# A change to a kernel

A Trainium2 kernel in Tile. Each change is traced through the code before it is run; then its result is given, and at the end why.

## The inputs

From the reference program:

~~~python
D_MODEL = 1024
BATCH = 1
SEQ = 512
DEPTH = 1
CHUNK = 64
N_HEADS_A = 4
HEAD_DIM_A = 64
WIDTH_A = N_HEADS_A * 2 * HEAD_DIM_A
Q_BLOCK = 128
N_HEADS_B = 8
HEAD_DIM_B = 64
WIDTH_B = N_HEADS_B * HEAD_DIM_B
N_PREV_CHUNKS = 8
REL_CLIP = 128
IN_COLS = 3 * WIDTH_A + 3 * WIDTH_B + 2 * D_MODEL
N_EXPERTS = 32
TOP_K = 4
D_FF = 1024
SWIGLU_ALPHA = 1.702
SWIGLU_LIMIT = 7.0
EXPERT_BLOCK = 128
DEEPNORM_ALPHA = (2 * DEPTH) ** 0.25
DEEPNORM_BETA = (8 * DEPTH) ** -0.25
LN_EPS = 1e-5
HEAD_DIM = D_MODEL // 16
NSA_HEADS = 6
NSA_KV_GROUPS = 2
NSA_HPG = NSA_HEADS // NSA_KV_GROUPS
CMP_BLOCK = 32
CMP_STRIDE = 16
CMP_HIDDEN = 2 * HEAD_DIM
SLC_BLOCK = 64
SLC_TOPN = 16
WINDOW = 512
NSA_QBLOCK = 64
FORCE_BONUS = 1000.0
NEG_BIG = -1e30
LB_FLOOR = 1e-30
SB_HEADS = 4
SB_QBLOCK = 128
HG_HEADS = 6
HG_KDIM = HEAD_DIM
HG_VDIM = HEAD_DIM
HG_CHUNK = 64
NUM_BUCKETS = 32
MAX_DISTANCE = 128
D_NSA = NSA_HEADS * HEAD_DIM
D_KV = NSA_KV_GROUPS * HEAD_DIM
D_SB = SB_HEADS * HEAD_DIM
def setup_inputs(seed=0):
    out = dict(first_inputs(seed))
    for name, value in second_inputs(seed + 1).items():
        if name != "x":
            out[name + "_2"] = value
    return out
def setup_inputs(seed=0):
    import zlib
    import numpy as np
    out = dict(_drawn_inputs(seed))
    spreads = {}
    factors = {'b_gate': 8.0,
     'lambda_q1': 24.477,
     'lambda_k1': 3.869,
     'lambda_q2': 4.906,
     'lambda_k2': 6.718,
     'subln_w': 5.452,
     'rel_bias': 8.0,
     'w_branch_b': 3.459,
     'b_router': 8.0,
     'b_exp_in': 8.0,
     'b_exp_out': 8.0,
     'cmp_pos_2': 8.0,
     'w_ck1_2': 5.547,
     'w_ck2_2': 5.529,
     'hg_norm_w_2': 5.943,
     'rel_bias_2': 5.089,
     'ln_b_2': 2.667}
    for name, (base, spread) in spreads.items():
        noise = np.random.default_rng([zlib.crc32(name.encode()), seed]).standard_normal(out[name].shape)
        drawn = base * np.exp(spread * noise) if base else spread * noise
        out[name] = jnp.asarray(drawn.astype(out[name].dtype))
    for name, factor in factors.items():
        out[name] = (out[name] * factor).astype(out[name].dtype)
    return out
~~~

## The kernel

This version passes the check below. Parts that the changes do not touch are left out, as marked.

~~~python
from contextlib import ExitStack
import numpy as np
import concourse.bacc as bacc
import concourse.bass as bass
import concourse.mybir as mybir
import concourse.tile as tile
from concourse._compat import with_exitstack
from concourse.bass_utils import run_bass_kernel_spmd
F32 = mybir.dt.float32
FR = mybir.dt.float32r
BF = mybir.dt.bfloat16
I32 = mybir.dt.int32
U32 = mybir.dt.uint32
AF = mybir.ActivationFunctionType
OP = mybir.AluOpType
AX = mybir.AxisListType
NEG = -1.0e30
ALPHA = 2.0 ** 0.25
NS, NH = 17, 10
LL = 4, 2
CE = 20
LP = 1
HF, SF = 104, 85
GX = 12
OL, OS, OL2, OS2, OE = 1, 1, 3, 1, 26
PK = (0, 2)
GMAX = 7.0 * (1.0 + float(np.tanh(7.0 * 0.851)))
def f(ap):
    return ap.bitcast(F32)
def mix_in(main, fill, nm, nf):
    i = j = 0
    for _ in main:
        i += 1
        while j * nm < i * nf:
            j += 1
            if next(fill, 1):
                break
    for _ in fill:
        pass
class K:
    def __init__(self, tc, ctx, a, out, dbg):
        self.tc, self.nc, self.a, self.out, self.dbg = tc, tc.nc, a, out, dbg
        E = ctx.enter_context
        self.const = E(tc.tile_pool(name="const", bufs=1))
        self.S = E(tc.tile_pool(name="S", bufs=NS))
        self.W = E(tc.tile_pool(name="W", bufs=2))
        self.P = E(tc.tile_pool(name="P", bufs=2, space=bass.MemoryType.PSUM))
        self.D = E(tc.tile_pool(name="D", bufs=1, space=bass.MemoryType.DRAM))
        self.n = 0
        self.ws_init()
    def uid(self, s):
        self.n += 1
        return f"{s}_{self.n}"
    def slot(self, shape, dt=FR, name="s"):
        small = int(np.prod(shape[1:])) <= 1024
        return self.S.tile(shape, dt, name=self.uid(name), tag="H" if small else "S", bufs=NH if small else NS)
    def ps(self, shape, tag, bufs):
        return self.P.tile(shape, F32, name=self.uid(tag), tag=tag, bufs=bufs)
    def mm(self, shape=(128, 512)):
        return self.ps(list(shape), "mm", 4)
    def tp(self, shape=(128, 4, 128)):
        return self.ps(list(shape), "tp", 2)
    def sc(self, shape=(128, 512)):
        return self.ps(list(shape), "sc", 2)
    def w(self, shape, dt, tag, bufs=2):
        return self.W.tile(shape, dt, name=self.uid(tag), tag=tag, bufs=bufs)
    def mm3(self, out, l, r, start, stop, **kw):
        (lh, ll), (rh, rl) = l, r
        mm = self.nc.tensor.matmul
        mm(out, lh, rh, start=start, stop=False, **kw)
        mm(out, lh, rl, start=False, stop=False, **kw)
        mm(out, ll, rh, start=False, stop=stop, **kw)
    def mm3s(self, ops, start, stop):
        for x, y in ((0, 0), (0, 1), (1, 0)):
            for out, l, r in ops:
                self.nc.tensor.matmul(out, l[x], r[y], start=start and x == y, stop=stop and x == 1)
    def split(self, src, hi, lo, scale=1.0):
        nc = self.nc
        nc.scalar.activation(hi, src, AF.Copy, scale=scale)
        if scale == 1.0:
            nc.vector.tensor_tensor(lo, src, f(hi), op=OP.subtract)
        else:
            nc.vector.scalar_tensor_tensor(lo, src, scale, f(hi), op0=OP.mult, op1=OP.subtract)
    def ws_init(self):
        self.plan, self.raws, self.ready = [], [], []
        self.ws_ld = self.ws_sp = self.ws_used = 0
        self.look_l, self.look_s = 2, 1
        self.ws_cap = 1 << 30
    def ws_add(self, shape, *pieces):
        self.plan.append((shape, pieces))
    def ws_cols(self, w, c0, n):
        w3 = w.rearrange("(k p) c -> p k c", p=128)[:, :, c0:c0 + n]
        self.ws_add([128, w3.shape[1], n], (lambda r: r, w3))
# ... lines 94 to 111 left out
    def ws_get(self):
        i = self.ws_used
        self.ws_used += 1
        self.ws_pump(i + 1 + self.look_s + self.look_l, i + 1 + self.look_s)
        r = self.ready[i]
        self.ready[i] = None
        return r
    def gb(self, g, b):
        t = self.slot([128, 2, 1024], F32, "gb")
        for i, n in enumerate((g, b)):
            ap = self.a[n]
            self.nc.sync.dma_start(t[:, i, :], bass.AP(tensor=ap.tensor, offset=ap.offset, ap=[[0, 128], [1, 1024]]))
        return t[:, 0, :], t[:, 1, :]
    def consts(self):
        nc, c = self.nc, self.const
        t = self.w([128, 512], I32, "s")
        nc.gpsimd.iota(t[:, :128], pattern=[[1, 128]], base=0, channel_multiplier=-1)
        self.ident = c.tile([128, 128], F32, name="ident")
        nc.vector.tensor_scalar(self.ident, t[:, :128], 0.0, None, op0=OP.is_equal)
        self.ones = c.tile([128, 128], F32, name="ones")
        nc.vector.memset(self.ones, 1.0)
        self.eps = c.tile([128, 1], F32, name="eps")
        nc.vector.memset(self.eps, 1e-5)
        self.mhalf = c.tile([128, 8], F32, name="mhalf")
        nc.vector.memset(self.mhalf, -0.5)
    def dists(self):
        nc = self.nc
        self.dist = self.slot([128, 512], F32, "dist")
        t2 = self.w([128, 512], I32, "s")
        nc.gpsimd.iota(t2, pattern=[[1, 512]], base=-384, channel_multiplier=-1)
        nc.scalar.activation(self.dist, t2, AF.Abs)
    def ln(self, x, g, b, out, pool=1):
# ... lines 144 to 153 left out
        for i in range(2):
# ... lines 155 to 157 left out
            (nc.gpsimd if i < pool else nc.vector).tensor_tensor(out[:, sl], out[:, sl], b[:, sl], op=OP.add)
    def transp(self, src, i, hi, lo):
        nc = self.nc
        for g in range(2):
            tp = self.tp()
            for k in range(4):
                nc.tensor.transpose(tp[:, k, :], src[:, (4 * g + k) * 128:(4 * g + k + 1) * 128], self.ident)
            self.split(tp, hi[g][:, :, i * 128:(i + 1) * 128], lo[g][:, :, i * 128:(i + 1) * 128])
    def block1(self):
# ... lines 167 to 170 left out
        xT = [xs[i // 2][:, i % 2, :] for i in range(4)]
# ... lines 172 to 177 left out
        def gate_cols(n):
            jj, t, x = n // 4, n // 2 % 2, n % 2
            self.ws_cols(w_in, 3072 + t * 1024 + jj * 256 + 128 * x, 128)
# ... lines 181 to 205 left out
        hd = self.D.tile([512, 1024], F32, name="hd")
# ... lines 207 to 214 left out
        def proj_t(ps, w, c):
            for k in range(8):
                self.mm3(ps, (w[0][:, k, c:c + 128], w[1][:, k, c:c + 128]), rt(k), k == 0, k == 7)
                yield
# ... lines 219 to 240 left out
        def scores(qk, i, biases):
            kl = (i + 1) * 128
            sc = [self.sc() for _ in range(2)]
            q = slice(i * 128, i * 128 + 128)
            ps = [slice(0, 64), slice(64, 128)]
            self.mm3s([(sc[s][:, :kl], (qk[p, 0, 0, q], qk[p, 0, 1, q]), (qk[p, 1, 0, :kl], qk[p, 1, 1, :kl]))
                       for s, p in enumerate(ps)], True, True)
            return [self.softmax_exp(sc[s], kl, biases[s][:, 512 - kl:]) for s in range(2)]
        def attn_a(u):
            qk, vt = units.pop(u), vts.pop(u)
            slope = 2.0 ** (-8.0 * (u + 1) / 4)
            bias = self.w([128, 512], F32, "bias", 3)
            nc.gpsimd.tensor_scalar(bias, self.dist, slope, None, op0=OP.mult)
            nc.gpsimd.memset(bias[0:64, 448:512], -NEG)
            o = self.mm()
            aT = self.slot([128, 4, 512], F32, "aT")
            vc = slice((u % 2) * 128, (u % 2) * 128 + 128)
            def finish(i, p0):
                self.pT(p0, i, aT)
                yield
                self.pv(o, i, lambda kt: vt[:, kt, vc], aT)
            last = None
            for i in range(4):
                kl = (i + 1) * 128
                (p0, s0), (p1, s1) = scores(qk, i, (bias, bias))
                r = self.w([128, 2], F32, "rc", 4)
                nc.vector.reciprocal(r[:, 0:1], s0)
# ... lines 268 to 280 left out
            nc.tensor.matmul(ss, self.ones, sq, start=True, stop=True)
            nc.scalar.activation(sq, ss, AF.Sqrt, scale=1.0 / 128, bias=self.eps)
            rr = self.w([128, 512], F32, "p", 4)
            nc.vector.reciprocal(rr, sq)
            nc.vector.scalar_tensor_tensor(rr, o, sub, rr, op0=OP.mult, op1=OP.mult)
            self.split(rr, outT[0][0][u], outT[0][1][u])
        def attn_b(j):
            qk, vt = units.pop(j + 4), vts.pop(j + 4)
            o = [self.mm() for _ in range(2)]
            biases = []
            for s in range(2):
                hd = 2 * j + s
                bias = self.w([128, 512], F32, "bias", 3)
                nc.gpsimd.tensor_copy(bias[:, 0:256], nrb0[:, hd:hd + 1].to_broadcast([128, 256]))
                nc.scalar.dma_start(bias[:, 256:512], bass.AP(tensor=rbd.tensor, offset=rbd.offset + 384 * hd + 127,
                                                              ap=[[8 * 384 - 1, 128], [1, 256]]))
                nc.gpsimd.memset(bias[0:64, 448:512], -NEG)
                biases.append(bias)
            aTs = [self.slot([128, 4, 512], F32, "aT") for _ in range(2)]
            vc = slice((j % 2) * 128, (j % 2) * 128 + 128)
            def finish(i, ps):
                for s, p0 in enumerate(ps):
                    self.pT(p0, i, aTs[s])
                yield
                for s in range(2):
                    self.pv(o[s], i, lambda kt: vt[:, kt, vc], aTs[s])
                    yield
# ... lines 308 to 321 left out
            for s in range(2):
                hp = slice(64 * s, 64 * s + 64)
                self.split(o[s][hp], outT[1][0][j][hp], outT[1][1][j][hp])
        gts = {}
        def gate(n):
            jj, t, x = n // 4, n // 2 % 2, n % 2
            if n % 4 == 0:
                gts[jj] = self.slot([128, 2, 2, 512], F32, "gt")
            ps = self.mm()
            yield from proj_t(ps, self.ws_get(), 0)
            j = 8 * t + 2 * jj + x
            nc.scalar.activation(gts[jj][:, t, x, :], ps, AF.Tanh, scale=0.5, bias=hbg[:, j:j + 1])
        mTh = [self.slot([128, 4, 512], FR, "mTh") for _ in range(2)]
        mTl = [self.slot([128, 4, 512], FR, "mTl") for _ in range(2)]
        def branch(hf):
            for q in range(4):
# ... lines 338 to 342 left out
                for t in range(2):
                    ps = self.mm()
                    for k in range(4):
                        cs = slice(q % 2 * 128, q % 2 * 128 + 128)
                        self.mm3(ps, (wts[t][0][:, k, cs], wts[t][1][:, k, cs]),
                                 (outT[t][0][k], outT[t][1][k]), k == 0, k == 3)
                        yield
# ... lines 350 to 352 left out
                nc.vector.tensor_tensor(m[0], m[0], m[1], op=OP.add)
                self.split(m[0], mTh[hf][:, q, :], mTl[hf][:, q, :], scale=0.5)
        def fill(u):
            if u < 7:
                yield from unit_proj(u + 1)
            for n in range(u, GX if u == 7 else u + 1):
                yield from gate(n)
        first = unit_proj(0)
        for i in range(4):
            h = self.slot([128, 1024], F32, "h4")
            self.ln(xT[i], g, b, h, LP)
            nc.sync.dma_start(hd[i * 128:(i + 1) * 128, :], h)
            self.transp(h, i, hTh, hTl)
            for _ in range(4 * (i > 0) + 4 * (i == 3)):
                next(first)
        self.look_l, self.look_s = 2, 1
        for _ in first:
# ... lines 370 to 374 left out
        sub = c.tile([128, 1], F32, name="sub")
        nc.scalar.dma_start(sub, a["subln_w"].rearrange("(p o) -> p o", o=1))
        bgate = c.tile([128, 16], F32, name="bgate")
        nc.scalar.dma_start(bgate, a["b_gate"])
        lamj = self.w([128, 512], F32, "s")[:, :64]
        lams = c.tile([128, 4], F32, name="lams")
# ... lines 381 to 384 left out
        nlam = c.tile([128, 1], F32, name="nlam")
        nc.vector.scalar_tensor_tensor(nlam, lams[:, 1:2], -0.2, lams[:, 0:1], op0=OP.add, op1=OP.subtract)
        nc.vector.tensor_scalar(sub, sub, 0.8, None, op0=OP.mult)
        hbg = c.tile([128, 16], F32, name="hbg")
        nc.vector.tensor_scalar(hbg, bgate, 0.5, None, op0=OP.mult)
        for u in range(8):
            if u == 2:
                rbd = self.D.tile([128, 8, 384], F32, name="rbd")
                nrb0 = c.tile([128, 8], F32, name="nrb0")
                for hf in range(2):
# ... lines 395 to 401 left out
                    nc.vector.tensor_copy(nrb0[:, 4 * hf:4 * hf + 4], rb[:, :, 0])
            g = attn_a(u) if u < 4 else attn_b(u - 4)
            mix_in(g, fill(u), 8 if u < 4 else 16, (8 * (GX - 7) if u == 7 else 24 if u % 2 == 0 else 40))
        if self.dbg == "attn":
            for br in range(2):
                for k in range(4):
                    t = self.w([128, 512], F32, "p", 4)
                    nc.vector.tensor_tensor(t, f(outT[br][0][k]), f(outT[br][1][k]), op=OP.add)
                    nc.sync.dma_start(self.out[(br * 4 + k) * 128:(br * 4 + k + 1) * 128, :], t)
            return
        for hf in range(2):
# ... lines 413 to 418 left out
        if self.dbg == "merged":
            for k in range(8):
                t = self.w([128, 512], F32, "p", 4)
                nc.vector.tensor_tensor(t, f(mTh[k // 4][:, k % 4, :]), f(mTl[k // 4][:, k % 4, :]), op=OP.add)
                nc.sync.dma_start(self.out[k * 128:(k + 1) * 128, :], t)
            return
        self.look_l, self.look_s = OL, OS
        self.moe_consts()
        self.moe_bias()
        h1d = self.D.tile([512, 1024], F32, name="h1d")
        self.h1d = h1d
        def sink(i, h1):
            tk = slice(128 * i, 128 * i + 128)
            nc.scalar.dma_start(h1d[tk, :], h1)
            if self.dbg == "h1":
                nc.sync.dma_start(self.out[tk, :], h1)
            self.route(i, h1)
            nc.scalar.activation(self.acc[i // 2][:, i % 2, :], h1, AF.Copy, scale=ALPHA)
# ... lines 437 to 440 left out
        def w_in(e):
            for k in range(8):
                self.ws_add([128, 2048], (lambda r: r, a["w_exp_in"][e, k * 128:(k + 1) * 128, :]))
        def w_out(e):
            for k in range(4):
                self.ws_add([128, 2, 1024], (lambda r: r, a["w_exp_out"][e, k * 256:(k + 1) * 256, :]
                                             .rearrange("(k p) c -> p k c", p=128)))
# ... lines 448 to 454 left out
    def moe_consts(self):
# ... lines 456 to 458 left out
        self.br = c.tile([128, 32], F32, name="br")
        ap = a["b_router"]
        nc.scalar.dma_start(self.br, bass.AP(tensor=ap.tensor, offset=ap.offset, ap=[[0, 128], [1, 32]]))
        it = self.w([128, 512], I32, "s")
        nc.gpsimd.iota(it[:, :128], pattern=[[1, 128]], base=1, channel_multiplier=0)
        self.iota1 = c.tile([128, 128], F32, name="iota1")
        nc.vector.tensor_copy(self.iota1, it[:, :128])
        self.iota32 = c.tile([128, 32], F32, name="iota32")
        nc.vector.tensor_scalar(self.iota32, self.iota1[:, :32], -1.0, None, op0=OP.add)
        it = self.w([128, 512], I32, "s")
        nc.gpsimd.iota(it[:, :128], pattern=[[1, 128]], base=0, channel_multiplier=-1)
        self.tri = c.tile([128, 128], BF, name="tri")
        nc.vector.tensor_scalar(self.tri, it[:, :128], 0.0, None, op0=OP.is_gt)
        self.onesb = c.tile([128, 128], BF, name="onesb")
        nc.vector.memset(self.onesb, 1.0)
        self.pidx = c.tile([128, 1], F32, name="pidx")
        nc.vector.tensor_scalar(self.pidx, it[:, 0:1], -1.0, None, op0=OP.mult)
        self.pbig = c.tile([128, 1], F32, name="pbig")
        nc.vector.tensor_scalar(self.pbig, self.pidx, 65536.0, None, op0=OP.add)
        self.pidx1 = c.tile([128, 1], F32, name="pidx1")
        nc.vector.tensor_scalar(self.pidx1, self.pidx, 1.0, None, op0=OP.add)
        e64 = c.tile([64, 32], FR, name="e64")
        for i in range(2):
            sl = slice(32 * i, 32 * i + 32)
            nc.vector.tensor_copy(e64[sl, :], self.ident[sl, sl])
        self.e64 = e64
        self.selb = c.tile([128, 4, 32], BF, name="selb")
        self.posm = c.tile([128, 4, 32], F32, name="posm")
        self.V = c.tile([128, 4, 32, 4], BF, name="V")
# ... lines 488 to 490 left out
        self.gk = c.tile([128, 4, 4], F32, name="gk")
        self.gate_in = {}
        self.G = c.tile([128, 4, 32], F32, name="G")
        self.ybuf = self.D.tile([2048, 1024], F32, name="ybuf")
        self.identb = c.tile([128, 128], BF, name="identb")
        nc.vector.tensor_copy(self.identb, self.ident)
    def oh4(self, ixf):
        oh = self.w([128, 4, 32], F32, "oh4", 1)
        self.nc.vector.tensor_tensor(oh, self.iota32[:, None, :].to_broadcast([128, 4, 32]),
                                     ixf[:, :, None].to_broadcast([128, 4, 32]), op=OP.is_equal)
        return oh
    def route(self, i, h1):
# ... lines 503 to 515 left out
        nc.vector.max(out=mx, in_=lg)
        ix = self.w([128, 8], U32, "ix")
        nc.vector.max_index(out=ix, in_max=mx, in_values=lg)
        ixf = self.w([128, 4], F32, "ixf", 4)
        nc.vector.tensor_copy(ixf, ix[:, 0:4])
        oh = self.oh4(ixf)
        sel = self.w([128, 32], F32, "sel")
# ... lines 523 to 525 left out
        for j in range(i + 1):
            nc.tensor.matmul(pp[:, :32], self.tri if j == i else self.onesb, self.selb[:, j, :], start=j == 0, stop=j == i)
        nc.vector.scalar_tensor_tensor(self.posm[:, i, :], pp[:, :32], 1.0, sel, op0=OP.add, op1=OP.mult)
        cs = self.w([128, 32], F32, "cs")
# ... lines 530 to 533 left out
    def gates_of(self, i):
# ... lines 535 to 539 left out
        sm = self.w([128, 1], F32, "gsm")
        nc.scalar.activation(g4, mx[:, 0:4], AF.Exp, bias=nm, accum_out=sm)
        nc.vector.reciprocal(sm, sm)
        nc.vector.tensor_scalar(g4, g4, sm, None, op0=OP.mult)
# ... lines 544 to 555 left out
    def moe_bias(self):
        nc, a = self.nc, self.a
        raw = self.slot([64, 2048], F32, "braw")
        for i in range(2):
            nc.scalar.dma_start(raw[32 * i:32 * i + 32, :], a["b_exp_in"])
        self.bin = self.slot([64, 2048], FR, "bin")
        nc.scalar.activation(self.bin, raw, AF.Copy)
        nc.vector.tensor_tensor(raw[32:64, :], raw[32:64, :], f(self.bin[32:64, :]), op=OP.subtract)
        nc.scalar.activation(self.bin[32:64, :], raw[32:64, :], AF.Copy)
        self.bout = self.slot([32, 1024], F32, "bout")
        nc.scalar.dma_start(self.bout, a["b_exp_out"])
# ... lines 567 to 571 left out
    def acc_bias(self):
        nc = self.nc
        for i in range(4):
# ... lines 575 to 578 left out
            for n in range(2):
                pb = self.sc()
                nsl = slice(512 * n, 512 * n + 512)
                nc.tensor.matmul(pb, gT, self.bout[:, nsl], start=True, stop=True)
                av = self.acc[i // 2][:, i % 2, nsl]
                nc.vector.tensor_tensor(av, av, pb, op=OP.add)
    def onehot(self, e):
        oh = self.w([128, 4, 128], BF, "oh", 1)
        self.nc.vector.tensor_tensor(oh, self.iota1[:, None, :].to_broadcast([128, 4, 128]),
                                     self.posm[:, :, e:e + 1].to_broadcast([128, 4, 128]), op=OP.is_equal)
        return oh
    def moe_index(self, e):
        return self.slots_of(self.onehot(e), [self.V[:, i, e, :] for i in range(4)])
    def slots_of(self, oh, V):
        nc = self.nc
        ps = self.tp()
        for i in range(4):
            nc.tensor.matmul(ps[:, 0, :4], oh[:, i, :], V[i], start=i == 0, stop=i == 3)
        ixf = self.w([128, 2], F32, "sxf")
        nc.vector.tensor_reduce(out=ixf[:, 1:2], in_=ps[:, 0, 0:4], axis=AX.X, op=OP.add)
        nc.vector.tensor_reduce(out=ixf[:, 0:1], in_=ps[:, 0, 0:3], axis=AX.X, op=OP.add)
        ix = self.w([128, 2], I32, "sx", 6)
        nc.vector.tensor_scalar(ix, ixf, self.pbig, None, op0=OP.add)
        return ix.bitcast(U32)
    def moe_gather(self, e, ix):
        nc = self.nc
        xg = self.xg[e % 2]
        nc.gpsimd.indirect_dma_start(out=xg, out_offset=None, in_=self.h1d[:, :],
                                     in_offset=bass.IndirectOffsetOnAxis(ap=ix[:, 0:1], axis=0),
                                     bounds_check=511, oob_is_err=False)
        return xg
    def t128(self, src, scale=1.0):
        nc = self.nc
        xT = [self.slot([128, 8, 128], FR, "xT") for _ in range(2)]
        for g in range(2):
            tp = self.tp()
            for k in range(4):
                nc.tensor.transpose(tp[:, k, :], src[g][:, k * 128:(k + 1) * 128], self.ident)
            ks = slice(4 * g, 4 * g + 4)
            self.split(tp, xT[0][:, ks, :], xT[1][:, ks, :], scale)
        return xT
    def moe_h(self, xT, ones, brow, get):
        nc = self.nc
        hb = [self.mm() for _ in range(4)]
        for n in range(4):
            nc.tensor.matmul(hb[n], ones, brow[:, n * 512:(n + 1) * 512], start=True, stop=False)
        for k in range(8):
            wh, wl = get()
            for n in range(4):
                nsl = slice(n * 512, n * 512 + 512)
                self.mm3(hb[n], (xT[0][:, k, :], xT[1][:, k, :]), (wh[:, nsl], wl[:, nsl]), False, k == 7)
        return hb
    def swiglu(self, hb):
        nc = self.nc
        r = []
        for n in range(2):
            t = self.w([128, 512], F32, "s", 2)
            nc.scalar.activation(t, hb[n], AF.Tanh, scale=0.851)
            u = self.w([128, 512], F32, "p", 4)
            nc.scalar.activation(u, hb[2 + n], AF.Identity, bias=1.0)
            nc.vector.scalar_tensor_tensor(t, t, 1.0, hb[n], op0=OP.add, op1=OP.mult)
            nc.vector.tensor_scalar(u, u, 8.0, -6.0, op0=OP.min, op1=OP.max)
            nc.vector.scalar_tensor_tensor(u, t, GMAX, u, op0=OP.min, op1=OP.mult)
            r.append(u)
        return r
    def moe_y(self, aT, get):
        yb = [self.sc() for _ in range(2)]
        for k2 in range(4):
            wh, wl = get()
            for kk in range(2):
                k = 2 * k2 + kk
                for n in range(2):
                    nsl = slice(n * 512, n * 512 + 512)
                    self.mm3(yb[n], (aT[0][:, k, :], aT[1][:, k, :]), (wh[:, kk, nsl], wl[:, kk, nsl]), k == 0, k == 7)
        return yb
    def y_out(self, yb, ix):
        nc = self.nc
        y = self.slot([128, 1024], F32, "h4")
        for n in range(2):
            nc.scalar.copy(y[:, n * 512:n * 512 + 512], yb[n])
        self.moe_scatter(y, ix)
    def moe_scatter(self, y, ix):
        self.nc.gpsimd.indirect_dma_start(out=self.ybuf[:, :], out_offset=bass.IndirectOffsetOnAxis(ap=ix[:, 1:2], axis=0),
                                          in_=y, in_offset=None, bounds_check=2047, oob_is_err=False)
    def plane(self, k):
        r = []
        for i in range(4):
            yp = self.slot([128, 1024], F32, "yp")
            self.nc.gpsimd.dma_start(yp, self.ybuf[k * 512 + i * 128:k * 512 + i * 128 + 128, :])
            r.append(yp)
        return k, r
    def combine(self, k, yp):
        for i in range(4):
            av = self.acc[i // 2][:, i % 2, :]
            if k in PK:
                self.nc.scalar.activation(yp[i], yp[i], AF.Copy, scale=self.gk[:, i, k:k + 1])
                self.nc.gpsimd.tensor_tensor(av, av, yp[i], op=OP.add)
            else:
                self.nc.vector.scalar_tensor_tensor(av, yp[i], self.gk[:, i, k:k + 1], av, op0=OP.mult, op1=OP.add)
    def count(self):
        nc, c = self.nc, self.const
        pc = self.sc()
        for i in range(4):
            nc.tensor.matmul(pc[:, :32], self.onesb, self.selb[:, i, :], start=i == 0, stop=i == 3)
        self.xb = xb = c.tile([128, 32], F32, name="xb")
        nc.vector.tensor_scalar(xb, pc[:, :32], 128.0, None, op0=OP.is_gt)
        for n in (256.0, 384.0):
            nc.vector.scalar_tensor_tensor(xb, pc[:, :32], n, xb, op0=OP.is_gt, op1=OP.add)
        self.nx = c.tile([128, 2], F32, name="nx")
        nc.vector.tensor_reduce(out=self.nx[:, 0:1], in_=xb, axis=AX.X, op=OP.add)
        nxi = c.tile([128, 2], I32, name="nxi")
        nc.vector.tensor_copy(nxi[:, 0:1], self.nx[:, 0:1])
        self.nxi = nxi
    def overflow(self, free):
        nc, a = self.nc, self.a
        n = nc.values_load(self.nxi[0:1, 0:1], min_val=0, max_val=16)
        with self.tc.For_i(0, n, 1) as j:
            t = self.slot([128, 256], F32, "ovf")
            jf, ef, bf, ecol = (t[:, x:x + 1] for x in range(4))
            cum, le, oe = t[:, 32:64], t[:, 64:96], t[:, 96:128]
            nc.vector.tensor_copy(jf, self.iota32[:, bass.ds(j, 1)])
            nc.vector.tensor_tensor_scan(cum, self.xb, self.iota32[:, 0:1].to_broadcast([128, 32]), 0.0, op0=OP.add, op1=OP.add)
            nc.vector.tensor_scalar(le, cum, jf, None, op0=OP.is_le)
            nc.vector.tensor_reduce(out=ef, in_=le, axis=AX.X, op=OP.add)
            nc.vector.tensor_tensor(le, le, self.xb, op=OP.mult)
            nc.vector.tensor_reduce(out=bf, in_=le, axis=AX.X, op=OP.add)
            nc.vector.tensor_tensor(bf, jf, bf, op=OP.subtract)
            nc.vector.tensor_scalar(bf, bf, 1.0, 128.0, op0=OP.add, op1=OP.mult)
            ei = self.w([128, 1], I32, "ovi", 1)
            nc.vector.tensor_copy(ei, ef)
            er = nc.sync.value_load(ei[0:1, 0:1], min_val=0, max_val=31)
            nc.vector.tensor_scalar(oe, self.iota32, ef, None, op0=OP.is_equal)
            pr = t[:, 128:256].rearrange("p (i e) -> p i e", i=4)
            pos = t[:, 4:8]
            oeb = oe[:, None, :].to_broadcast([128, 4, 32])
            nc.vector.tensor_tensor(pr, self.posm, oeb, op=OP.mult)
            nc.vector.tensor_reduce(out=pos, in_=pr, axis=AX.X, op=OP.add)
            nc.vector.tensor_scalar(pos, pos, bf, None, op0=OP.subtract)
            oh = self.w([128, 4, 128], BF, "oh", 1)
            nc.vector.tensor_tensor(oh, self.iota1[:, None, :].to_broadcast([128, 4, 128]),
                                    pos[:, :, None].to_broadcast([128, 4, 128]), op=OP.is_equal)
            V = self.w([128, 4, 4], BF, "ovV", 1)
            nc.vector.tensor_copy(V, self.V[:, :, 0, :])
            nc.vector.tensor_scalar(V[:, :, 0], pos, -1.0, self.pidx1, op0=OP.mult, op1=OP.add)
            nc.vector.tensor_tensor(pr, self.V[:, :, :, 3], oeb, op=OP.mult)
            nc.vector.tensor_reduce(out=t[:, 8:12], in_=pr, axis=AX.X, op=OP.add)
            nc.vector.tensor_copy(V[:, :, 3], t[:, 8:12])
            ix = self.slots_of(oh, [V[:, i, :] for i in range(4)])
            x = self.moe_gather(free, ix)
            xT = self.t128([x[:, :512], x[:, 512:]])
            nc.vector.tensor_scalar(ecol, self.pidx, 32.0, -32.0, op0=OP.is_ge, op1=OP.mult)
            nc.vector.tensor_tensor(ecol, ecol, self.pidx, op=OP.add)
            e64 = self.w([64, 2], FR, "ove", 1)
            nc.vector.tensor_scalar(e64[:, 0:1], ecol[:64, :], ef[:64, :], None, op0=OP.is_equal)
            raw, hi, lo = self.slot([128, 2048], F32, "oraw"), self.slot([128, 2048], FR, "ohi"), self.slot([128, 2048], FR, "olo")
            def get(w, k, shape):
                v = [x if len(shape) == 2 else x.rearrange("p (k c) -> p k c", k=2) for x in (raw, hi, lo)]
                nc.sync.dma_start(v[0], w)
                self.split(*v)
                return v[1:]
            w1 = a["w_exp_in"][bass.ds(er, 1)].rearrange("o (k p) c -> p (o k) c", p=128)
            w2 = a["w_exp_out"][bass.ds(er, 1)].rearrange("o (k p) c -> p (o k) c", p=128)
            it = iter(range(8))
            def get1():
                k = next(it)
                return get(w1[:, k, :], k, [128, 2048])
            it2 = iter(range(4))
            def get2():
                k = next(it2)
                return get(w2[:, 2 * k:2 * k + 2, :], k, [128, 2, 1024])
            hb = self.moe_h(xT, e64[:, 0:1].to_broadcast([64, 128]), self.bin, get1)
            aT = self.t128(self.swiglu(hb), 0.5)
            self.y_out(self.moe_y(aT, get2), ix)
    def moe(self):
        nc = self.nc
        self.look_l, self.look_s = LL
        self.ws_cap = self.moe_end
        self.ws_pump(self.ws_used + 5, self.ws_used + 1)
        ix, xg, xT = {}, {}, {}
        for e in range(2):
            ix[e] = self.moe_index(e)
            xg[e] = self.moe_gather(e, ix[e])
        x0 = xg.pop(0)
        xT[0] = self.t128([x0[:, :512], x0[:, 512:]])
        aT = None
        def y(e):
            self.y_out(self.moe_y(aT, self.ws_get), ix.pop(e))
        for e in range(32):
            if e == OE:
                self.overflow(e % 2)
            if e + 2 < 32:
                ix[e + 2] = self.moe_index(e + 2)
                xg[e + 2] = self.moe_gather(e + 2, ix[e + 2])
            if e == CE:
                self.block2_consts()
            if e == 1:
                for i in range(4):
                    self.gates_of(i)
                self.acc_bias()
                self.count()
            pl = {30: (0,), 31: (1,)}.get(e, ())
            if e == 31:
                oh = self.onehot(31)
                tp = self.tp()
                for i in range(4):
                    nc.tensor.matmul(tp[:, i, :], oh[:, i, :], self.identb, start=True, stop=True)
                ohT = self.slot([128, 512], FR, "ohT")
                nc.scalar.copy(ohT, tp.rearrange("p i t -> p (i t)"))
                y(30)
            pl = [self.plane(k) for k in pl]
            hb = self.moe_h(xT.pop(e), self.e64[:, e:e + 1].to_broadcast([64, 128]), self.bin, self.ws_get)
            for x in pl:
                self.combine(*x)
            r = self.swiglu(hb)
            if 0 < e < 31:
                y(e - 1)
            if e == 31:
                pl = [self.plane(k) for k in (2, 3)]
            aT = self.t128(r, 0.5)
            if e + 1 < 32:
                x1 = xg.pop(e + 1)
                xT[e + 1] = self.t128([x1[:, :512], x1[:, 512:]])
        self.ws_cap = self.moe_end + 2
        yb = self.moe_y(aT, self.ws_get)
        for x in pl:
            self.combine(*x)
        yt = self.slot([128, 2, 1024], FR, "yt")
        for n in range(2):
            nsl = slice(512 * n, 512 * n + 512)
            self.split(yb[n], yt[:, 0, nsl], yt[:, 1, nsl])
        def last(i):
            for n in range(2):
                nsl = slice(512 * n, 512 * n + 512)
                ps = self.mm()
                for x in range(2):
                    nc.tensor.matmul(ps, ohT[:, 128 * i:128 * i + 128], yt[:, x, nsl], start=x == 0, stop=x == 1)
                av = self.acc[i // 2][:, i % 2, nsl]
                nc.vector.scalar_tensor_tensor(av, ps, self.G[:, i, 31:32], av, op0=OP.mult, op1=OP.add)
        self.moe_last = last
    def softmax_exp(self, sc, kl, bias):
        nc = self.nc
        s = self.w([128, 512], F32, "s", 2)
        mn = self.w([128, 1], F32, "mn", 4)
        nc.vector.tensor_tensor_reduce(s[:, :kl], sc[:, :kl], bias, op0=OP.add, op1=OP.min, scale=1.0, scalar=3e38,
                                       accum_out=mn)
        p = self.w([128, 512], F32, "p", 4)
        sm = self.w([128, 1], F32, "sm", 6)
        nc.scalar.activation(p[:, :kl], s[:, :kl], AF.Exp, scale=-1.0, bias=mn, accum_out=sm)
        return p, sm
    def pT(self, p, i, aT):
        tp = self.tp()
        for kt in range(i + 1):
            self.nc.tensor.transpose(tp[:, kt, :], p[:, kt * 128:(kt + 1) * 128], self.ident)
        kl = 128 * i + 128
        self.nc.scalar.copy(aT[:, i, :kl], tp.rearrange("p k t -> p (k t)")[:, :kl])
    def pv(self, o, i, v, aT, start=True, stop=True):
        for kt in range(i + 1):
            self.nc.tensor.matmul(o[:, i * 128:(i + 1) * 128], v(kt), aT[:, i, kt * 128:(kt + 1) * 128],
                                  start=start and kt == 0, stop=stop and kt == i)
    def block2_plan(self):
        w, a = self.a["w_in_2"], self.a
        c0 = 0
        for n in [256] * 2 + [128] * 10 + [256, 128, 18] + [128] * 4 + ["w_ck1_2", "w_cv1_2"] + [128] * 11:
            if isinstance(n, str):
                for x in range(2):
                    self.ws_add([128, 8, 128], (lambda r: r, a[n][1024 * x:1024 * x + 1024].rearrange("(k p) c -> p k c", p=128)))
            else:
                self.ws_cols(w, c0, n)
                c0 += n
        for n in range(4):
            self.ws_cols(a["w_out_2"], n * 256, 256)
    def block2_consts(self):
# ... lines 851 to 853 left out
        self.tmask = c.tile([128, 6, 64], mybir.dt.uint8, name="tmask")
        nc.vector.tensor_copy(self.tmask.rearrange("p a b -> p (a b)"), cs[:, :384])
        self.triI = c.tile([128, 128], F32, name="triI")
        nc.vector.tensor_copy(self.triI, cs[:, 384:512])
        lb = c.tile([128, 6, 3], F32, name="lb")
        nc.scalar.dma_start(lb[:, 0, :], a["hg_lb_2"])
        self.hnw = c.tile([128, 3], F32, name="hnw")
# ... lines 861 to 871 left out
    def block2_bias(self):
# ... lines 873 to 878 left out
        self.t5d = self.D.tile([128, 6, 384], F32, name="t5d")
        self.t5f = c.tile([128, 6], F32, name="t5f")
# ... lines 881 to 899 left out
    def block2(self):
        nc, a = self.nc, self.a
        TT, TS, STT, ACT = nc.vector.tensor_tensor, nc.vector.tensor_scalar, nc.vector.scalar_tensor_tensor, nc.scalar.activation
        t2c = self.slot([128, 896], F32, "t2c")
        self.pmask, self.smask, self.sbig, self.m01 = t2c[:, :128], t2c[:, 128:256], t2c[:, 256:384], t2c[:, 384:]
        nc.sync.dma_start(t2c, a["cst"][:, 512:])
        xTh = [self.slot([128, 4, 512], FR, "xTh") for _ in range(2)]
        xTl = [self.slot([128, 4, 512], FR, "xTl") for _ in range(2)]
        x2d = self.D.tile([512, 1024], F32, name="x2d")
        g, b = self.gb("ln2_g", "ln2_b")
        rt = lambda k: (xTh[k // 4][:, k % 4, :], xTl[k // 4][:, k % 4, :])
        rtt = lambda k, i: (xTh[k // 4][:, k % 4, i * 128:(i + 1) * 128], xTl[k // 4][:, k % 4, i * 128:(i + 1) * 128])
        self.look_l, self.look_s = 1, 1
        self.ws_cap = len(self.plan)
        T = {}
        def hv_proj(i, w):
            ps = self.mm()
            for x in range(2):
                for k in range(8):
                    self.mm3(ps[:, 256 * x:256 * x + 256], rtt(k, i), (w[x][0][:, k, :], w[x][1][:, k, :]), k == 0, k == 7)
            nc.scalar.copy(T["hv"][:, i, :], ps)
        for i in range(4):
            self.moe_last(i)
        for i in range(4):
# ... lines 924 to 926 left out
            if self.dbg == "x2":
                nc.sync.dma_start(self.out[i * 128:(i + 1) * 128, :], x2)
            self.transp(x2, i, xTh, xTl)
            if i == 0:
                T["hv"] = self.slot([128, 4, 512], F32, "hv")
                whv = [self.ws_get() for _ in range(2)]
            else:
                hv_proj(i - 1, whv)
        hv_proj(3, whv)
        if self.dbg == "x2":
            return
        def proj_t(n=128):
            w = self.ws_get()
            ps = self.mm()
            for k in range(8):
                self.mm3(ps[:n], (w[0][:, k, :], w[1][:, k, :]), rt(k), k == 0, k == 7)
                yield
            self.pj = ps
        def P_fq(j):
            T["hj", j] = self.slot([128, 4, 512], F32, "hj")
            yield from proj_t()
            nc.vector.tensor_copy(T["hj", j][:, 0, :], self.pj)
            yield from proj_t()
            nc.scalar.copy(T["hj", j][:, 1, :], self.pj)
        def P_stick():
            for n, sc in (("sq", 0.125), ("sk", 1.0)):
                T[n] = self.slot([128, 2, 2, 512], FR, n)
                for j in range(2):
                    yield from proj_t()
                    self.split(self.pj, T[n][:, 0, j, :], T[n][:, 1, j, :], scale=sc)
            T["sv"] = self.slot([128, 4, 256], F32, "sv")
            w = self.ws_get()
            for i2 in range(2):
                ps = self.mm()
                for i in range(2):
                    for k in range(8):
                        self.mm3(ps[:, 256 * i:256 * i + 256], rtt(k, 2 * i2 + i), (w[0][:, k, :], w[1][:, k, :]),
                                 k == 0, k == 7)
                        if k % 2:
                            yield
                nc.scalar.copy(T["sv"][:, 2 * i2:2 * i2 + 2, :], ps.rearrange("p (i d) -> p i d", i=2))
        def P_v():
# ... lines 969 to 984 left out
            TS(T["g"], tp[:, :, :18], 0.5, 0.5, op0=OP.mult, op1=OP.add)
            T["k"] = self.slot([128, 2, 2, 512], FR, "nk")
            for t in range(2):
                yield from proj_t()
                self.split(self.pj, T["k"][:, t, 0, :], T["k"][:, t, 1, :])
        def P_compress():
            Ys = []
            pos = self.w([128, 16], F32, "pos", 1)
            nc.sync.dma_start(pos, a["cmp_pos_2"])
            for t in range(2):
                yield from proj_t()
                Yr = self.slot([128, 16, 2, 32], F32, "Yr")
                Y = self.slot([128, 16, 2, 64], FR, "Y")
# ... lines 998 to 1003 left out
                nc.gpsimd.tensor_copy(Yr[:, :, :, 31], pos[:, :, None].to_broadcast([128, 16, 2]))
                self.split(Yr, Yv[:, 0], Yv[:, 1])
                Ys.append(Y)
            cw = self.slot([128, 704], F32, "cw")
            w2 = cw[:, 0:256].rearrange("p (a b c) -> p a b c", a=2, b=2)
            kr, vr = cw[:, 256:320], cw[:64, 320:448]
            nc.gpsimd.memset(cw[:, 256:448], 0.0)
            for t, n in enumerate(("w_ck2_2", "w_cv2_2")):
                for s in range(2):
                    nc.sync.dma_start(w2[:, t, s, :], a[n])
            for t in range(2):
                ps = self.sc()
                for jj in range(16):
                    if jj % 8 == 0:
                        w = self.ws_get()
                    nc.tensor.matmul(ps[:, :128], w[0][:, jj % 8, :], Ys[t][:, jj].rearrange("p x n -> p (x n)"),
                                     start=jj == 0, stop=False)
                    nc.tensor.matmul(ps[:, :64], w[1][:, jj % 8, :], Ys[t][:, jj, 0, :], start=False, stop=jj == 15)
                    if jj % 2:
                        yield
# ... lines 1024 to 1035 left out
                ps = self.sc()
                w2t = w2[:, t].rearrange("p s d -> p (s d)")
                if t == 0:
                    nc.tensor.matmul(ps[:, :64], w2t, x, start=True, stop=True)
                    for g in range(2):
                        nc.vector.tensor_copy(kr[64 * g:64 * g + 64, 32 * g:32 * g + 32], ps[64 * g:64 * g + 64, 32 * g:32 * g + 32])
                    T["kc"] = self.slot([128, 2, 64], FR, "kc")
                    self.split(kr, T["kc"][:, 0, :], T["kc"][:, 1, :])
                else:
                    nc.tensor.matmul(ps[:64, :128], x, w2t, start=True, stop=True)
                    for g in range(2):
                        nc.vector.tensor_copy(vr[32 * g:32 * g + 32, 64 * g:64 * g + 64], ps[32 * g:32 * g + 32, 64 * g:64 * g + 64])
                    T["vc"] = vr
        def P_nq():
            nq = [self.slot([128, 2, 2, 512], FR, "nq") for j in range(2)]
            T["nq"] = [nq[j // 2][:, j % 2] for j in range(3)]
            for j in range(3):
                yield from proj_t()
                self.split(self.pj, T["nq"][j][:, 0, :], T["nq"][j][:, 1, :], scale=-0.125)
        def silu(dst):
            t = self.w([128, 512], F32, "s", 2)
            ACT(t, self.pj, AF.Tanh, scale=0.5)
            STT(dst, t, 1.0, self.pj, op0=OP.add, op1=OP.mult)
        mT = {}
        def mslot(j):
            q = j // 4
            if q not in mT:
                mT[q] = self.slot([128, 4, 512], FR, "mTh"), self.slot([128, 4, 512], FR, "mTl")
            return mT[q][0][:, j % 4, :], mT[q][1][:, j % 4, :]
        def P_zh():
            for j in range(3):
                yield from proj_t()
                z = self.slot([128, 512], F32, "z")
                silu(z)
                tp = self.tp()
                for c in range(4):
                    nc.tensor.transpose(tp[:, c, :], T["ho"][:, j, 128 * c:128 * c + 128], self.ident)
                t = self.w([128, 512], F32, "p", 4)
                STT(t, tp.rearrange("p c t -> p (c t)"), self.hnw[:, j:j + 1], z, op0=OP.mult, op1=OP.mult)
                self.split(t, *mslot(5 + j), scale=0.5)
        def P_z():
            z4, z1 = self.slot([128, 4, 512], F32, "z4"), self.slot([128, 512], F32, "z1")
            T["z"] = [z4[:, x, :] for x in range(4)] + [z1]
            for j in range(5):
                yield from proj_t()
                silu(T["z"][j])
        def mix(j, o):
            t = self.w([128, 512], F32, "p", 4)
            for s in range(2):
                hp = slice(64 * s, 64 * s + 64)
                TT(t[hp], T["z"][j][hp], o[s][hp], op=OP.mult)
            self.split(t, *mslot(j), scale=0.5)
        def hgrn():
            T["ho"] = self.slot([128, 3, 512], F32, "ho")
            lb = self.lb
            for j in range(3):
                f_, q, lf, key = (T["hj", j][:, x, :] for x in range(4))
                ACT(key, f_, AF.Abs)
                ACT(key, key, AF.Exp, scale=-1.0)
                ACT(key, key, AF.Ln, bias=1.0)
                STT(key, f_, 0.0, key, op0=OP.min, op1=OP.subtract)
                ACT(lf, key, AF.Exp)
                ACT(lf, lf, AF.Ln, scale=lb[:, 4, j:j + 1], bias=lb[:, 2, j:j + 1])
                TT(key, key, f_, op=OP.subtract)
                ACT(key, key, AF.Exp, bias=lb[:, 5, j:j + 1])
                yield
                B = f_
# ... lines 1103 to 1114 left out
                yield
                hps = slice(0, 64), slice(64, 128)
                ps = self.sc(), self.tp()
                ps = ps[0], ps[1].rearrange("p i t -> p (i t)")
                for c in range(4):
                    cs = slice(128 * c, 128 * c + 128)
                    for hh, hp in enumerate(hps):
                        nc.tensor.matmul(ps[hh][:, cs], K2[hp, cs], Q2[hp, cs], start=True, stop=True)
# ... lines 1123 to 1126 left out
                for lv in range(6):
                    half = 2 << lv
                    L = S4[:, 2 + lv % 2, :]
# ... lines 1130 to 1132 left out
                    R = Bv[:, :, 0, half - 1:half].to_broadcast([128, 4 * nb, half])
# ... lines 1134 to 1151 left out
                QK = self.slot([128, 2, 512], F32, "hw")
# ... lines 1153 to 1159 left out
                D = self.w([128, 4], F32, "hD")
# ... lines 1161 to 1168 left out
                S = self.w([128, 128], F32, "hS", 2)
# ... lines 1170 to 1172 left out
                for c in range(4):
                    cs = slice(128 * c, 128 * c + 128)
                    if c < 3:
                        U = self.sc()
# ... lines 1177 to 1199 left out
        def stick():
            c0 = (0, 0, 384, 640)
            def pair():
                return self.slot([128, 2, 512], F32, "sa"), self.slot([128, 2, 768], F32, "sb")
            def at(p, kt, x=slice(None)):
                return p[kt > 0][:, x, c0[kt]:c0[kt] + 512 - 128 * kt]
            for j in range(2):
# ... lines 1207 to 1298 left out
                def finish(i, br, ps):
                    for s, p0 in enumerate(ps):
                        self.pT(p0, i, aTs[br][s])
                    yield
                    for s in range(2):
                        self.pv(o[s], i, lambda kt: T["v"][:, br, kt, :], aTs[br][s], False, br == 1 and i == 3)
                        yield
# ... lines 1306 to 1329 left out
        def chain(*gs):
            for x in gs:
                yield from x
# ... lines 1333 to 1376 left out
def tile_kernel(ctx: ExitStack, tc: tile.TileContext, a, out, dbg=None):
    k = K(tc, ctx, a, out, dbg)
    k.block1()
    if dbg not in ("attn", "merged", "h1"):
        k.moe()
        k.block2()
# ... lines 1383 to 1394 left out
    def pair(c0):
        return [c0 + 64 * h + d for h in (0, 3, 1, 4, 2, 5) for d in range(64)]
    def span(c0, n):
        return list(range(c0, c0 + n))
# ... lines 1399 to 1427 left out
def build(arrs, out_shape=(512, 1024), dbg=None):
    nc = bacc.Bacc("TRN2", target_bir_lowering=False, num_devices=1)
    aps = {}
    for n, v in arrs.items():
        aps[n] = nc.dram_tensor(f"in_{n}_dram", v.shape, mybir.dt.from_np(v.dtype), kind="ExternalInput").ap()
    o = nc.dram_tensor("out_0_dram", out_shape, F32, kind="ExternalOutput").ap()
    with tile.TileContext(nc) as tc:
        tile_kernel(tc, aps, o, dbg)
    return nc
def kernel(**inputs):
    arrs = lay_out(inputs)
    nc = build(arrs)
    r = run_bass_kernel_spmd(nc, [{f"in_{n}_dram": v for n, v in arrs.items()}], core_ids=[0])
    return r.results[0]["out_0_dram"].reshape(1, 512, 1024)
~~~

## The check

Each version is built for the chip and then run in the instruction-level simulator with its race detector on. The run must end, and the outputs must be finite and agree with the reference within bounds. A version can fail by a data race, a semaphore race, a deadlock, NaN or inf, wrong values, a read of memory that it has not written, or a refusal by the build. The simulator fills memory that was never written with NaN and refuses most reads of bytes that still belong to an earlier tile. Tile gives a tile its slot at its first write; tiles of one tag take their slots in the order in which the code first writes them, while other ready work may be reordered; a deadlock over slots is found when the kernel is built. The race detector takes semaphore waits and drains, with what follows from them, as order. Queue order serves between TensorE's matmuls and transposes, except in the row-tile case below; on another engine it does not order a compute instruction's write after an earlier compute instruction's read, whatever the distance. It also counts as data races, when nothing orders them, two engines on one PSUM bank and 32-partition quadrant, reads included; two matmuls from different row tiles of one tiling mode into one bank and quadrant; and two Pool instructions in which different Q7 cores both read or both write the same 16 partitions, the cores being counted from each operand's start partition. A wait on an engine's compute instruction covers its earlier compute instructions. Most reads of SBUF or PSUM bytes last written under another tensor's name are refused, padding included.

## Change 1, to the kernel above

~~~diff
--- before.py
+++ after.py
@@ -622,11 +622,12 @@
         hb = [self.mm() for _ in range(4)]
         for n in range(4):
             nc.tensor.matmul(hb[n], ones, brow[:, n * 512:(n + 1) * 512], start=True, stop=False)
-        for k in range(8):
+        k = n = 0
+        while k < 8:
             wh, wl = get()
-            for n in range(4):
-                nsl = slice(n * 512, n * 512 + 512)
-                self.mm3(hb[n], (xT[0][:, k, :], xT[1][:, k, :]), (wh[:, nsl], wl[:, nsl]), False, k == 7)
+            for c in range(0, wh.shape[1], 512):
+                self.mm3(hb[n], (xT[0][:, k, :], xT[1][:, k, :]), (wh[:, c:c + 512], wl[:, c:c + 512]), False, k == 7)
+                k, n = k + n // 3, (n + 1) % 4
         return hb
     def swiglu(self, hb):
         nc = self.nc
@@ -643,13 +644,14 @@
         return r
     def moe_y(self, aT, get):
         yb = [self.sc() for _ in range(2)]
-        for k2 in range(4):
+        k = n = 0
+        while k < 8:
             wh, wl = get()
-            for kk in range(2):
-                k = 2 * k2 + kk
-                for n in range(2):
-                    nsl = slice(n * 512, n * 512 + 512)
-                    self.mm3(yb[n], (aT[0][:, k, :], aT[1][:, k, :]), (wh[:, kk, nsl], wl[:, kk, nsl]), k == 0, k == 7)
+            if len(wh.shape) == 3:
+                wh, wl = (x.rearrange("p k c -> p (k c)") for x in (wh, wl))
+            for c in range(0, wh.shape[1], 512):
+                self.mm3(yb[n], (aT[0][:, k, :], aT[1][:, k, :]), (wh[:, c:c + 512], wl[:, c:c + 512]), k == 0, k == 7)
+                k, n = k + n, 1 - n
         return yb
     def y_out(self, yb, ix):
         nc = self.nc
@@ -730,25 +732,17 @@
             nc.vector.tensor_tensor(ecol, ecol, self.pidx, op=OP.add)
             e64 = self.w([64, 2], FR, "ove", 1)
             nc.vector.tensor_scalar(e64[:, 0:1], ecol[:64, :], ef[:64, :], None, op0=OP.is_equal)
-            raw, hi, lo = self.slot([128, 2048], F32, "oraw"), self.slot([128, 2048], FR, "ohi"), self.slot([128, 2048], FR, "olo")
-            def get(w, k, shape):
-                v = [x if len(shape) == 2 else x.rearrange("p (k c) -> p k c", k=2) for x in (raw, hi, lo)]
-                nc.sync.dma_start(v[0], w)
-                self.split(*v)
-                return v[1:]
             w1 = a["w_exp_in"][bass.ds(er, 1)].rearrange("o (k p) c -> p (o k) c", p=128)
             w2 = a["w_exp_out"][bass.ds(er, 1)].rearrange("o (k p) c -> p (o k) c", p=128)
-            it = iter(range(8))
-            def get1():
-                k = next(it)
-                return get(w1[:, k, :], k, [128, 2048])
-            it2 = iter(range(4))
-            def get2():
-                k = next(it2)
-                return get(w2[:, 2 * k:2 * k + 2, :], k, [128, 2, 1024])
-            hb = self.moe_h(xT, e64[:, 0:1].to_broadcast([64, 128]), self.bin, get1)
+            it = iter([w[:, k, c:c + 512] for w in (w1, w2) for k in range(8) for c in range(0, w.shape[2], 512)])
+            def get():
+                raw, hi, lo = self.w([128, 512], F32, "bias", 3), self.w([128, 512], FR, "p", 4), self.w([128, 512], FR, "p", 4)
+                nc.sync.dma_start(raw, next(it))
+                self.split(raw, hi, lo)
+                return hi, lo
+            hb = self.moe_h(xT, e64[:, 0:1].to_broadcast([64, 128]), self.bin, get)
             aT = self.t128(self.swiglu(hb), 0.5)
-            self.y_out(self.moe_y(aT, get2), ix)
+            self.y_out(self.moe_y(aT, get), ix)
     def moe(self):
         nc = self.nc
         self.look_l, self.look_s = LL
~~~

### Trace

1. Hunks in order.
 - `moe_h`: the nested `k`, `n` loops become one running pair. It steps through whatever width `get()` returns and touches the four `mm` banks and the indices into `xT` and `wh`/`wl`.
 - `moe_y`: the same for two `sc` banks, with a flattening `rearrange` for 3-D weights.
 - `overflow`: the three `S`-tag tiles `oraw`, `ohi`, `olo` go. `get1`/`get2` become one `get` with tag `bias` (3 bufs) for raw and tag `p` (4 bufs) for hi and lo. Pieces are 512 columns wide, taken from one iterator over `w1` then `w2`.

2. `moe_h` on the main path. The plan entry is `self.ws_add([128, 2048], ...)`, and the old body sliced `wh[:, nsl]` up to 2048, so `wh.shape[1]` is 2048 and `c` takes 0, 512, 1024, 1536.
 - Start k=0, n=0. After c=0: `k + 0//3` = 0, n=1. After c=512: k=0, n=2. After c=1024: k=0, n=3. After c=1536: `k + 3//3` = 1, n = 4%4 = 0.
 - The second get therefore starts at k=1, n=0, and a middle one at k=4, n=0.
 - The last get has k=7 for all four columns, with `stop` = `k == 7` true for each bank. Then k=8 and the `while` ends after eight gets.
 - The tuple assignment evaluates its right side with the old n, so the increment uses n=3 and not 0. Bank n meets column 512n, as before.

3. `moe_h` in the overflow loop. `get()` gives [128, 512], so `range(0, 512, 512)` has one trip.
 - Gets 1 to 4 use n = 0, 1, 2, 3 with k=0, and k rises after the fourth. Get 32 is k=7, n=3, and then k=8. Thirty-two gets.
 - Does piece m match (k, n)? The iterator yields, for w1, k outermost and c = 0, 512, 1024, 1536 inside. Piece 4k+n is row block k, column block n. They agree.

4. `moe_y` on the main path. The plan shape is [128, 2, 1024], so `len(wh.shape) == 3` and the rearrange gives [128, 2048] with column 1024*kk + c.
 - Start k=0, n=0. c=0: (0,0), then k=0, n=1. c=512: (0,1), then k=1, n=0. c=1024: (1,0), the kk=1 half. c=1536: (1,1), then k=2, n=0.
 - Fourth get: k=6, 6, 7, 7, then 8. Start is set at k=0 once per bank and stop at k=7 once per bank.
 - Does the generator read `wh` after it is rebound? The tuple `(wh, wl)` is built when the generator is created, and unpacking finishes before the names are bound. The operand is contiguous along the row, and the partition stays dim 0.

5. `moe_y` in the loop. `wh` is 2-D, so the branch is skipped; sixteen gets of one trip each.
 - w2's pieces are k outer, c = 0, 512 inside, since `w.shape[2]` is 1024. Piece 2k+n matches (k, n).
 - The iterator holds 8*4 + 8*2 = 48 items and 32 + 16 = 48 are taken, so neither `StopIteration` nor a leftover arises. `moe_h` runs to its end before `moe_y`, so w2 starts exactly at item 32.

6. DRAM addressing. `w1` is `[bass.ds(er, 1)]` rearranged to [128, 8, 2048]. `w[:, k, c:c + 512]` is [128, 512] and matches raw. The last w2 slice is k=7, columns 512:1024, within bounds. `er` is loaded on `nc.sync` and these DMAs are issued on `nc.sync`, the same engine. Building all the slices at once makes patterns only and issues nothing. Both sides are F32, so no cast is asked of a queue that cannot cast.

7. Who writes the new bytes first? `raw` is filled over all 512 columns by the DMA. `split` writes all of `hi` by the ACT copy, and all of `lo` by a VectorE subtract reading `raw` and `f(hi)`. The matmul reads exactly 512 columns of each under those names. Both have the FR dtype that the old `ohi`/`olo` had, and all tiles start at partition 0, so the subtract's two SBUF inputs share a quadrant. The output per bank is 512 fp32, one bank.

8. Could the rotation through `p` deadlock? Get 1 takes p slots 0 and 1, get 2 takes 2 and 3, get 3 needs the first pair.
 - That pair is released by the three matmuls of get 1, which need only `xT`, `hb[0]` and the pair itself. `hb` holds all four `mm` banks from before the first get, so no PSUM tile is awaited in the middle.
 - After get 32 `swiglu` takes two `p` tiles for `u`, while the last weight pair may still be live: 2 + 2 = 4. The `u` tiles come after in write order and wait only on matmuls already in the code.
 - First gets of `moe_y`: u0 and u1 are live and hi/lo take the other two. The next hi waits for u0, read last by the transposes of `t128`. Those need `tp` banks and an `xT` slot, neither of which waits for a `moe_y` weight. No cycle.

9. Are older `p` or `bias` tiles held across the call? Overflow is entered at e=26, at the head of the iteration. Iteration 25 made `r` and consumed it with `aT = self.t128(r, 0.5)` before the loop turned. Printed `bias` users are in the two attention routines, long past. The `ovf`, `xT` and `h4` tiles use other tags. `ws_pump` is left out; the printed lines put no `p` tile across this point.

10. `bias` rotates through 3 slots. DMA m+3 overwrites the raw read by the ACT copy and VectorE subtract of piece m. Is this ordered? Tile attaches waits on every reader to a reused slot. Queue order between DMAs is not relied on, and each conversion waits on its own DMA's completion, as the Trainium skill's DMA page requires (the full increment of 16 means landed data).
 - Removed waits: the single raw/hi/lo trio serialised each trip. Its protection covered those tiles only, and they no longer exist.

11. Does the accumulation group still hold? Each `hb[n]` opens with `start=True` from the bias matmul and sits alone in its bank, as do `yb[0]` and `yb[1]`. By the Trainium skill's PSUM page a first matmul clears only its own bank, so the interleaving over n does not harm a neighbour. The order of sums in each bank is unchanged.

12. Space. `[128, 512]` at 4 bytes is 2048 bytes, equal to the existing `p` and `bias` tiles, with the same bufs 4 and 3, so the tags do not grow. The `S` tag keeps 17 slots and gains three free ones in the loop.

13. Weighing. Indices, flags, piece counts and first writers agree on both callers. The riskiest new access is the reuse of `p` for `hi`/`lo` around `swiglu`'s `u` tiles. It closes on `aT = self.t128(self.swiglu(hb), 0.5)`, which reads both `u` tiles ahead of any `moe_y` weight. Residual doubt lies in the unprinted `ws_pump` and in 48 register-addressed DMAs per trip against 12. The forecast is a pass.

Verdict before the run: it passes the check (chance of passing: 90 in 100).

### Result

The version passed the check.

## Why change 1 passed

A near version deadlocked:

~~~text
DeadlockException: Deadlock detected!
Tile hS_2996_15406 (needed by I-15407, InstMemset from kernel.py::1172) is waiting for a slot of tag 'hS' of pool 'W' (bufs=2); all of that tag's slots are held by hS_2906_14727, hS_2951_15042.
Tile ovf_2408_11853 (needed by I-11841, BassTileLoopBlock from kernel.py::697) is waiting for a slot of tag 'H' of pool 'S' (bufs=10); only 4 of that tag's slots are held (by xT_2400_11795, xT_2401_11796, xT_2404_11811, xT_2405_11812), but this control-flow block can't start until as many are free as its body uses.
[cut]
~~~

From that version to this one (the hunks that bear on the fault; one other is left out):

~~~diff
--- before.py
+++ after.py
@@ -733,23 +733,15 @@
             e64 = self.w([64, 2], FR, "ove", 1)
             nc.vector.tensor_scalar(e64[:, 0:1], ecol[:64, :], ef[:64, :], None, op0=OP.is_equal)
-            raw, hi, lo = self.slot([128, 1024], F32, "oraw"), self.slot([128, 1024], FR, "ohi"), self.slot([128, 1024], FR, "olo")
             w1 = a["w_exp_in"][bass.ds(er, 1)].rearrange("o (k p) c -> p (o k) c", p=128)
             w2 = a["w_exp_out"][bass.ds(er, 1)].rearrange("o (k p) c -> p (o k) c", p=128)
-            def pieces():
-                for k in range(8):
-                    for n in range(2):
-                        yield w1[:, k, n * 1024:n * 1024 + 1024]
-                for k in range(8):
-                    yield w2[:, k, :]
-            it = pieces()
+            it = iter([w[:, k, c:c + 512] for w in (w1, w2) for k in range(8) for c in range(0, w.shape[2], 512)])
             def get():
+                raw, hi, lo = self.w([128, 512], F32, "bias", 3), self.w([128, 512], FR, "p", 4), self.w([128, 512], FR, "p", 4)
                 nc.sync.dma_start(raw, next(it))
                 self.split(raw, hi, lo)
                 return hi, lo
-            def get2():
-                return [x[:, None, :] for x in get()]
             hb = self.moe_h(xT, e64[:, 0:1].to_broadcast([64, 128]), self.bin, get)
             aT = self.t128(self.swiglu(hb), 0.5)
-            self.y_out(self.moe_y(aT, get2), ix)
+            self.y_out(self.moe_y(aT, get), ix)
     def moe(self):
         nc = self.nc
~~~

The easiest place to break is slot space at the entry of `with self.tc.For_i(0, n, 1) as j:`. By the near version's message, the block cannot start until as many slots of a tag are free as its body uses.

`slot` sends tiles of at most 1024 elements per partition to tag `H`, with `NH` = 10. At `e == OE` four are held. By the printed code these are likely the two `aT` tiles of expert 25, needed by the later `y(e - 1)`, and the two of `xT[26]`. Six stay free.

Both versions' bodies write `ovf`, two `xT` from the gathered rows, two from `swiglu`, and `h4`: six in `H`. The near version added `oraw`, `ohi` and `olo` at `[128, 1024]`, which also fall in `H`, making nine. The message names `ovf_2408_11853`, tag `H`, and four `xT` holders. The `hS` line, from `kernel.py::1172`, is likely a consequence.

The line that keeps this version right is `raw, hi, lo = self.w([128, 512], F32, "bias", 3), ...`. It moves the pieces to pool `W`, where all 3 `bias` and 4 `p` slots can come free before the loop. In the kernel before the change the trio was `[128, 2048]`, tag `S`, so `H` stayed at six.

On a chip. No chip run of this version is shown, and a pass in the simulator leaves that open.

The trace in hindsight. The forecast was right. Steps 8, 9 and 12 carried the pass on slots: the `p` rotation has no cycle, no older `p` or `bias` tile is held at e=26, and the trio leaves tag `S`. Steps 2 to 5 closed the index risk, with 32 + 16 = 48 pieces taken in order. What the trace never did was count tag `H` at the loop's entry, where six are needed and six are free; step 9 only noted that `ovf`, `xT` and `h4` use other tags. The pass settles step 13's doubt about `ws_pump` and the 48 DMAs per trip, in the simulator only. Step 9 touched the left-out `ws_pump`.

To carry over. When tiles inside a `For_i` body change size or pool, recompute which tag `slot` gives them, and compare the body's count per tag, or all of the tag's slots where the body makes more tiles than that (as with `bias` and `p` here), with the slots left free by tiles that live across the loop.
